# A change to a kernel

A Trainium2 kernel in raw Bass. Each change is traced through the code before it is run; then its result is given, and at the end why.

## The inputs

From the reference program:

~~~python
D_MODEL = 1024
BATCH = 1
SEQ = 512
DEPTH = 2
N_CONV_LAYERS = DEPTH // 2
N_ATTN_LAYERS = DEPTH - N_CONV_LAYERS
N_HEADS = 8
HEAD_DIM = D_MODEL // (2 * N_HEADS)
V_HEAD_DIM = 2 * HEAD_DIM
CONV_WIDTH = 31
FFN_CONV_WIDTH = 3
D_FF = ((8 * D_MODEL // 3 + 255) // 256) * 256
N_BUCKETS = 32
MAX_DISTANCE = 128
MAX_EXACT = N_BUCKETS // 2
Q_BLOCK = 128
EPS = 1e-6
DEPTH_2 = 1
A_HEADS = 8
A_HEAD_DIM = 64
A_WIDTH = A_HEADS * A_HEAD_DIM
IDX_HEADS = 4
IDX_DIM = 64
TOPK_MAX = 256
B_HEADS = 8
B_NOPE_DIM = 64
B_ROPE_DIM = 32
B_QK_DIM = B_NOPE_DIM + B_ROPE_DIM
B_V_DIM = 64
B_WIDTH = B_HEADS * B_V_DIM
Q_LORA = 256
KV_LORA = 128
ROPE_THETA = 10000.0
REL_BUCKETS = 32
REL_MAX_DIST = 128
N_BRANCHES = 2
D_FF_2 = 4 * D_MODEL
NEG_INF = -1e30
IN_SIZES = (A_WIDTH, A_HEAD_DIM, A_HEAD_DIM, IDX_HEADS * IDX_DIM, IDX_DIM, IDX_HEADS,
            Q_LORA, KV_LORA, B_ROPE_DIM, N_BRANCHES * D_MODEL)
D_IN = sum(IN_SIZES)
_drawn_inputs = setup_inputs
def setup_inputs(seed=0):
    out = dict(first_inputs(seed))
    for name, value in second_inputs(seed + 1).items():
        if name != "x":
            out[name + "_2"] = value
    return out
def setup_inputs(seed=0):
    import zlib
    import numpy as np
    out = dict(_drawn_inputs(seed))
    spreads = {}
    factors = {'cm_b1': 4.041,
     'cm_ln_b': 3.046,
     'lam': 3.021,
     'ffn_dwb': 3.052,
     'attn_norm_g_2': 7.311,
     'b_gate_2': 8.0,
     'q_latent_norm_g_2': 8.0,
     'kv_latent_norm_g_2': 8.0,
     'mlp_norm_g_2': 4.028,
     'final_norm_g_2': 2.769}
    for name, (base, spread) in spreads.items():
        noise = np.random.default_rng([zlib.crc32(name.encode()), seed]).standard_normal(out[name].shape)
        drawn = base * np.exp(spread * noise) if base else spread * noise
        out[name] = __import__('jax').numpy.asarray(drawn.astype(out[name].dtype))
    for name, factor in factors.items():
        out[name] = (out[name] * factor).astype(out[name].dtype)
    return out
~~~

## The kernel

This version passes the check below. Parts that the changes do not touch are left out, as marked.

~~~python
import math
from contextlib import ExitStack
import numpy as np
import concourse.bass as bass
from concourse import mybir
F32 = mybir.dt.float32
F32R = mybir.dt.float32r
I32 = mybir.dt.int32
BF16 = mybir.dt.bfloat16
ALU = mybir.AluOpType
ACT = mybir.ActivationFunctionType
AX = mybir.AxisListType
P = 128
S = 512
# ... lines 15 to 18 left out
H = 8
# ... lines 20 to 33 left out
LAST = (6, 7)
# ... lines 35 to 62 left out
C_SC1, C_THR, C_OWN, C_IQ, C_INV, C_COS, C_A, C_B, C_N = 0, 64, 65, 69, 197, 198, 199, 200, 201
# ... lines 64 to 67 left out
def weight_plan():
    plan = []
    def gemm(name, k0, k1, cols):
        for c in cols:
            for i, n in kparts(k1 - k0):
                plan.append((name, k0 + i, n, c, 256))
# ... lines 74 to 93 left out
    plan.append(("w_uv", 0, 1, 0, 512))
    for j in range(4):
        plan.append(("w_uq", 0, 2, 256 * j, 256))
        plan.append(("w_uk", 0, 1, 128 * j, 128))
# ... lines 98 to 106 left out
def turns():
    for unit in (2048.0, 1.0):
        rest, parts = 2 * math.pi, []
        for scale in (2.0 ** 5, 2.0 ** 14, 2.0 ** 23):
            parts.append(math.floor(rest * scale) / scale)
            rest -= parts[-1]
        yield 12582912.0 * unit, parts + [rest]
class Queue:
    def __init__(self, sem):
        self.sem, self.count, self.items, self.met = sem, 0, [], {}
    def wait(self, *tokens):
        for t in tokens:
            if t is not None and self.met.get(id(t[0]), 0) < t[1]:
                self.met[id(t[0])] = t[1]
                self.items.append((None, t[0], t[1]))
    def do(self, fn, waits=(), signal=True):
# ... lines 123 to 125 left out
        self.items.append((fn, self.sem if signal else None, 1))
        return (self.sem, self.count)
    def dma(self, fn, sem, waits=()):
        self.wait(*waits)
        self.items.append((fn, sem, 16))
# ... lines 131 to 138 left out
class Ring:
    def __init__(self, bufs):
        self.bufs, self.free, self.n = bufs, [() for _ in bufs], 0
    def take(self):
        i = self.n % len(self.bufs)
        self.n += 1
        free, self.free[i] = self.free[i], None
        assert free is not None, "a buffer taken before it was left"
        return i, self.bufs[i], free
def program(nc, ins, out, stop=None):
    _, place, NV = vector_places()
    plan = weight_plan()
    ctx = ExitStack()
    with ctx:
# ... lines 153 to 155 left out
        def sb(shape, dt=F32, where=None):
            names[0] += 1
            return (where or ctx).enter_context(nc.sbuf_tensor(f"t{names[0]}", shape, dt))
        T, V, A, G, SP = (Queue(sem(f"s_{x}")) for x in ("pe", "dve", "act", "pool", "sp"))
        banks = [ctx.enter_context(nc.psum_tensor(f"bank{i}", [P, S], F32)) for i in range(8)]
        def act(out_, in_, func, w=(), bias=0.0, scale=1.0, accum=None):
            if accum is None:
                return A.do(lambda e: e.activation(out_, in_, func, bias=bias, scale=scale), w)
            return A.do(lambda e: e.activation(out_, in_, func, bias=bias, scale=scale, accum_out=accum), w)
        def stt(out_, in0, scalar, in1, op0, op1, w=()):
            return V.do(lambda e: e.scalar_tensor_tensor(out=out_, in0=in0, scalar=scalar, in1=in1, op0=op0, op1=op1), w)
        def tt(out_, in0, in1, op, w=(), q=V):
            return q.do(lambda e: e.tensor_tensor(out_, in0, in1, op), w)
        def ts(out_, in0, s1, s2, op0, op1=None, w=(), q=V):
            if op1 is None:
                return q.do(lambda e: e.tensor_scalar(out_, in0, s1, None, op0), w)
            return q.do(lambda e: e.tensor_scalar(out_, in0, s1, s2, op0, op1), w)
        def copy(out_, in_, w=(), q=V):
            return q.do(lambda e: e.tensor_copy(out_, in_), w)
        def recip(out_, in_, w=()):
            return V.do(lambda e: e.reciprocal(out_, in_), w)
        def ttr(out_, in0, in1, scale, start, op0, op1, accum, w=()):
            return V.do(lambda e: e.tensor_tensor_reduce(out_, in0, in1, scale, start, op0, op1, accum), w)
        def mm(out_, lhsT, rhs, start, stop_, w=(), signal=False):
            return T.do(lambda e: e.matmul(out_, lhsT, rhs, start=start, stop=stop_, skip_group_check=True), w, signal)
        def turn(out_, in_, w=(), signal=False):
            return T.do(lambda e: e.transpose(out_, in_, ident[:, :]), w, signal)
        def mm3(out_, l, r, start, stop_, w=(), signal=False):
            mm(out_, l[0], r[0], start, False, w)
            mm(out_, l[0], r[1], False, False)
            return mm(out_, l[1], r[0], False, stop_, (), signal)
# ... lines 187 to 193 left out
        cst = sb([P, C_N])
        tab = sb([P, 40 + 256])
        ones = sb([P, P])
        ident = sb([P, P])
        causal = sb([P, S])
        small = sb([P, 96])
        tmp = Ring([sb([P, S]) for _ in range(4)])
        sq = Ring([sb([P, S]) for _ in range(4)])
        diag = Ring([sb([P, S]) for _ in range(2)])
        steps_t = sb([P, 4, S], BF16)
        steps = Ring([steps_t[:, x, :] for x in range(4)])
# ... lines 205 to 207 left out
        s_in = [sem(f"s_in{i}") for i in range(8)]
        s_out = sem("s_out")
        loads = {}
        def load(dst, src, s, w=()):
            SP.dma(lambda e: e.dma_start(dst, src), s, w)
            loads[id(s)] = loads.get(id(s), 0) + 16
            return (s, loads[id(s)])
        t_vec = load(vec[:, :], ins["vec"], s_in[0])
# ... lines 216 to 224 left out
        t_id0 = G.do(lambda e: e.memset(ident[:, :], 0.0))
        t_id = G.do(lambda e: e.affine_select(out=ident[:, :], in_=ident[:, :], pattern=[[-1, P]],
# ... lines 227 to 231 left out
        for name, _, n, _, c in plan:
            offs.append(at.get(name, 0))
# ... lines 234 to 237 left out
        def fetch():
# ... lines 239 to 242 left out
            src = ins[name][offs[j]:offs[j] + P * n * c].rearrange("(p l) -> p l", p=P)
# ... lines 244 to 279 left out
        def fetch_raw(w=()):
            j = rstate["dma"]
            if j < len(mod_plan):
                l, ch, k = mod_plan[j]
                dst, src = raw[j % NRAW][:, :], ins[f"mod_w{l}"][ch * D + k * P:ch * D + (k + 1) * P, :]
# ... lines 285 to 292 left out
        t_c = load(c_act[:, :], ins["c"], s_in[3])
        for _ in range(NRAW):
            fetch_raw()
        t_x = [load(XT[:, t, :], ins["xT"].rearrange("(t p) s -> p t s", p=P)[:, t, :], s_in[4 + t % 4]) for t in range(4)]
        t_x += [None] * 4
        for t in range(4, DT):
            load(XT[:, t, :], ins["xT"].rearrange("(t p) s -> p t s", p=P)[:, t, :], s_in[t])
            t_x[t] = (s_in[t], 32)
            t_x[t - 4] = (s_in[t], 32)
        t_cst = load(cst[:, :], ins["cst"], s_in[1])
        t_tab = load(tab[:, :], ins["tab"], s_in[2])
        bank_free = {i: () for i in range(8)}
        class Banks:
            def __init__(self, ids):
                self.ids, self.free, self.n = ids, bank_free, 0
            def take(self):
                i = self.ids[self.n % len(self.ids)]
                self.n += 1
                free, self.free[i] = self.free[i], None
                assert free is not None, "a bank taken before it was left"
                return i, banks[i], free
# ... lines 314 to 322 left out
        def gemm(name, X, k0, k1, evac, groups=1):
            for g in range(groups):
                tiles = [acc.take() for _ in range(2)]
                for i, n in kparts(k1 - k0):
# ... lines 327 to 329 left out
                    for q, m in sorted(order, key=lambda x: x[1]) if i + n == k1 - k0 else order:
# ... lines 331 to 333 left out
                        first, last = i + q == 0, i + q == k1 - k0 - 1
                        tok = mm3(bank[:, :], ws, (xh, xl), first, last,
                                  list(tw) + list(tx) + (list(fr) if first else []),
                                  last or (q == n - 1 and m == 1))
                        if last:
# ... lines 339 to 350 left out
        def gemm_pair(name, X, evac):
            tiles = [acc.take() for _ in range(4)]
            for i, n in kparts(DT):
                blocks = [block(name, i, 1 - x) for x in range(2)]
                for q in range(n):
                    xh, xl, tx = X(i + q)
                    for m, (_, bank, fr) in enumerate(tiles):
                        hi, lo, tw, k = blocks[m // 2]
                        c = slice((m % 2) * P, (m % 2 + 1) * P)
                        first, last = i + q == 0, i + q == DT - 1
                        tok = mm3(bank[:, :], (hi[:, q, c], lo[:, q, c]), (xh, xl), first, last,
                                  list(tw) + list(tx) + (list(fr) if first else []), last or q == n - 1)
                        if last:
# ... lines 364 to 370 left out
        def gemm_tok(name, X, width, groups, evac):
            for g in range(groups):
                tiles = [acc.take() for _ in range(2)]
                toks = [None] * 4
                for i, n in kparts(DT):
                    hi, lo, tw, k = block(name, i)
                    for q in range(n):
                        xh, xl, tx = X(i + q)
                        for tb in range(4):
                            c = slice(tb * P, (tb + 1) * P)
                            first, last = i + q == 0, i + q == DT - 1
                            o = 256 * (tb % 2)
                            tok = mm3(tiles[tb // 2][1][:, o:o + width], (xh[:, c], xl[:, c]), (hi[:, q, :], lo[:, q, :]),
                                      first and tb % 2 == 0, last, list(tw) + list(tx) + (list(tiles[tb // 2][2]) if first else []),
                                      last or (q == n - 1 and tb == 3))
                            if last:
                                toks[tb] = tok
                    done_w[k] = tok
                    aside(beside)
                for x, (b, bank, _) in enumerate(tiles):
                    for y in range(2):
                        fr = evac(g, 2 * x + y, bank[:, 256 * y:256 * y + width], [toks[2 * x], toks[2 * x + 1]])
                    acc.free[b] = (fr,)
        class Sums:
# ... lines 395 to 397 left out
            def add(self, tile, toks, square=True, early=False):
                if square:
                    i, s, fr = sq.take()
                    t = act(s[:, :], tile, ACT.Square, list(toks) + list(fr))
                    src, w = s, [t]
                else:
                    t, src, w = None, tile, list(toks)
                if early:
                    if self.i == 0:
                        self.part = diag.take()
                        t2 = copy(self.part[1][:, :], src[:, :], w + list(self.part[2]))
# ... lines 409 to 413 left out
                    if early == "last":
# ... lines 415 to 422 left out
            def pair(self, tile, toks):
                i, s, fr = sq.take()
                t = act(s[:, :], tile, ACT.Square, list(toks) + list(fr))
# ... lines 426 to 429 left out
                i2, s2, t2 = self.half
                t = tt(s2[:, :], s2[:, :], s[:, :], ALU.add, [t, t2], G)
                sq.free[i], sq.free[i2] = (t,), (self.products(s2, [t]),)
                self.half = None
            def products(self, src, w):
                first, last = not self.begun, self.i == self.n
                self.begun = True
                for tb in range(4):
                    self.tok = mm(self.bank[:, tb:tb + 1], src[:, tb * P:(tb + 1) * P], ones[:, 0:1],
                                  first and tb == 0, last, [t_ones] + w + (list(self.fr) if first else []), tb == 3)
                return self.tok
            def begin(self, count, power=True):
                v, r = stat4.take()[1], stat4r.take()[1]
                t = ts(v, self.bank[:, 0:4], 1.0 / count, EPS if power else 0.0, ALU.mult, ALU.add, [self.tok])
# ... lines 444 to 449 left out
                for tb in range(4):
                    td = ts(d[:, tb * P:(tb + 1) * P], ident[:, :], v[:, tb:tb + 1], None, ALU.mult, None, [t, t_id] + list(fr))
                Sums.read = td
                self.d = i, d, td
            def end(self):
                i, d, td = self.d
                b, bank, bfr = spread.take()
                tp = mm(bank[:, :], ones[:, :], d[:, :], True, True, [td, t_ones] + list(bfr), True)
# ... lines 458 to 463 left out
        stat4, stat4r = Ring([cols(4)]), Ring([cols(4)])
# ... lines 465 to 483 left out
        def h_steps(r, gain, bias, gtok, keep=False):
# ... lines 485 to 487 left out
            def low():
# ... lines 489 to 494 left out
                tmp.free[i] = th[t] = (ta, tl)
            for t in range(DT):
                i, b, fr = tmp.take()
# ... lines 498 to 502 left out
                lows.append((t, i, b, ta, tv))
                if len(lows) > 1:
                    low()
                if t < DT - 1:
                    yield
# ... lines 508 to 510 left out
        def add_to_x(Y, ty, r, gain, gtok):
# ... lines 512 to 514 left out
            def add():
                t, i, b, tv = adds.pop(0)
                tx[t] = tt(x_tile(t), x_tile(t), b[:, :], ALU.add, [tv, tx[t]])
                tmp.free[i] = (tx[t],)
# ... lines 519 to 522 left out
            for t in range(DT):
                i, b, fr = tmp.take()
                tv = stt(b[:, :], Y[t], gain[:, t:t + 1], bank[:, :], ALU.mult, ALU.mult, [ty[t], tr, gtok] + list(fr))
                adds.append((t, i, b, tv))
# ... lines 527 to 531 left out
        class Squared:
            def __init__(self, Y, ty):
                self.s, self.Y, self.ty, self.late, self.old = Sums(DT), Y, ty, [], 0
                beside.append(self.steps())
            def add(self, m):
                if m < 6:
                    self.late.append(m)
# ... lines 539 to 542 left out
            def take(self, n):
                for q in [self.late.pop(0) for _ in range(n)]:
                    self.s.add(self.Y[q], [self.ty[q]], early="last" if q == 5 else True)
            def steps(self):
                while True:
                    self.take(self.old)
                    self.old = len(self.late)
                    yield
# ... lines 551 to 562 left out
        def modulation(chunks):
            for l, ch in chunks:
                a = 48 * l + 8 * ch
                for k in range(DT):
                    t = mod_column(l, ch, k)
                    if k < DT - 1:
                        yield
                tmod[l, ch] = tt(modv[:, a:a + 8], modv[:, a:a + 8], vcol("mod_b", a, 8), ALU.add, [t, t_vec])
                yield
# ... lines 572 to 600 left out
        with ExitStack() as ph:
# ... lines 602 to 607 left out
            U = sb([P, DT, PAD + S], F32, ph)
            C = sb([P, DT, S], F32, ph)
            dtap = Ring([sb([P, P], F32, ph) for _ in range(4)])
# ... lines 611 to 633 left out
            def conv_dve(t):
                tc[t] = ts(C[:, t, :], U[:, t, 0:S], vcol("cm_dw", t), vcol("cm_dwb", t), ALU.mult, ALU.add, [tu[t], t_pad, t_vec])
                for k in range(1, CONV):
                    tc[t] = stt(C[:, t, :], U[:, t, k:k + S], vcol("cm_dw", 8 * k + t), C[:, t, :], ALU.mult, ALU.add, [tc[t]])
                    if k % 6 == 0:
                        yield
            def conv_pe(t, then={}):
                b, bank, fr = acc.take()
                for k in range(CONV):
                    i, d, dfr = dtap.take()
                    t0 = act(d[:, :], ident[:, :], ACT.Copy, [t_id, t_vec] + list(dfr), scale=vcol("cm_dw", 8 * k + t))
                    tok = mm(bank[:, :], d[:, :], U[:, t, k:k + S], k == 0, k == CONV - 1, [t0, tu[t], t_pad] + list(fr), True)
# ... lines 646 to 653 left out
            def conv_beside():
                for t in range(DT):
                    if t in CONV_PE:
                        continue
                    while tu[t] is None:
                        yield
                    yield from conv_dve(t)
# ... lines 661 to 664 left out
            for j in range(4):
                beside[:] = [convs, mods] if j < 3 else [convs]
                held = {}
                def evac(m, b, bank, tok, j=j, held=held):
# ... lines 669 to 672 left out
                    i, o, fr = tmp.take()
# ... lines 674 to 676 left out
                    tmp.free[i] = (tu[t],)
# ... lines 678 to 686 left out
            early, last = [t for t in range(DT) if t not in LAST], LAST
# ... lines 688 to 714 left out
            for t in last:
                td[t] = tt(C[:, t, :], C[:, t, :], mu[:, :], ALU.subtract, [tmu, tc[t]])
            spread.free[b] = (td[last[1]],)
            i, o, fr = sq.take()
            t0 = tt(o[:, :], C[:, last[0], :], C[:, last[1], :], ALU.add, [td[x] for x in last] + list(fr))
            eb, ebank, efr = acc.take()
            for tb in range(4):
                te = mm(ebank[:, tb:tb + 1], o[:, tb * P:(tb + 1) * P], ones[:, 0:1], tb == 0, True, [t0] + list(efr), tb == 3)
            sq.free[i] = (te,)
            for t in last:
# ... lines 725 to 727 left out
            tn = ts(neg_g, vcol("cm_ln_g", 0, 8), -1.0, None, ALU.mult, None, [t_vec])
            te = ts(e4, ebank[:, 0:4], 1.0 / D, None, ALU.mult, None, [te])
# ... lines 730 to 733 left out
            t0 = ts(v4, v4, EPS, None, ALU.add, None, [t0])
# ... lines 735 to 737 left out
            for col, t0 in ((r4, t_r), (er4, t_er)):
                i, d, fr = diag.take()
                for tb in range(4):
                    t1 = ts(d[:, tb * P:(tb + 1) * P], ident[:, :], col[:, tb:tb + 1], None, ALU.mult, None, [t0, t_id] + list(fr))
                b, bank, bfr = acc.take()
                tp = mm(bank[:, :], ones[:, :], d[:, :], True, True, [t1, t_ones] + list(bfr), True)
                diag.free[i] = (tp,)
                banks2.append((b, bank, tp))
            (b, rb, tr), (b2, eb_, ter) = banks2
            lows = []
            def low():
                t, i, o, t1, ta = lows.pop(0)
                tv = tt(Hl[:, t, :], o[:, :], Hh[:, t, :].bitcast(F32), ALU.subtract, [ta, t1])
                tmp.free[i] = th[t] = (ta, tv)
            wr = ((T.sem, T.count),)
            for t in range(DT):
                i, o, fr = tmp.take()
# ... lines 755 to 758 left out
                lows.append((t, i, o, t1, ta))
# ... lines 760 to 776 left out
        end = settle()
# ... lines 778 to 781 left out
        def ffn_phase(l, xs, end, also=None):
            with ExitStack() as ph:
                HIDh = sb([P, FIRST_HALF, S], F32R, ph)
                HIDl = sb([P, FIRST_HALF, S], F32R, ph)
                Yt = sb([P, DT, S], F32, ph)
                Y = [Yt[:, t, :] for t in range(DT)]
                if also is not None:
                    work = also(ph, end)
# ... lines 790 to 797 left out
                for part, (a, b) in enumerate(FFN_CHUNKS):
                    hid = [None] * (b - a)
                    for j in range(a // 2, b // 2):
                        parts = {}
                        def evac(m, bk, bank, tok, j=j, parts=parts, a=a, hid=hid):
                            ch = 2 * j + m % 2
                            c = ch if m < 2 else 22 + ch
                            i, o, fr = tmp.take()
                            t0 = act(o[:, :], bank[:, :], ACT.Identity, [tok, t_vec] + list(fr),
                                     bias=vec[:, bcol + c:bcol + c + 1], scale=vec[:, w3 + 88 + c:w3 + 89 + c])
# ... lines 808 to 813 left out
                            else:
                                gi, go, t_g = parts[ch]
                                t3 = tt(o[:, :], o[:, :], go[:, :], ALU.mult, [t2, t_g])
                                tmp.free[gi] = (t3,)
                                hid[ch - a] = split_into(HIDh[:, ch - a, :], HIDl[:, ch - a, :], o[:, :], [t3], None, hid_read)
                                tmp.free[i] = hid[ch - a]
# ... lines 820 to 825 left out
                            ty[m] = act(Y[m], bank[:, :], ACT.Copy, [tok] + list(end))
                        else:
                            ty[m] = tt(Y[m], Y[m], bank[:, :], ALU.add, [tok, ty[m]])
                            ysq.add(m)
                        return (ty[m],)
                    gemm(f"ffn_out{l}", lambda q: (HIDh[:, q, :], HIDl[:, q, :], hid[q]), a, b, evac_y, 4)
                    hid_read = ((T.sem, T.count),)
                beside[:] = []
                all_of(work)
                g, tg = gated_gain(l, 5, 3)
                xs = add_to_x(Y, ty, ysq.s.over_partitions(D), g, tg)
            return xs, settle()
        xs, end = ffn_phase(0, xs, end, lambda ph, end: modulation([(0, 5)] + [(1, ch) for ch in range(6)]))
        rctx.close()
        if stop == "ffn0":
            finish()
            play()
            return
        class Core:
            def __init__(self, stat, score_ids, turn_ids, aT, pr, ahead=0, on_act=False):
                self.ahead, self.on_act = ahead, on_act
                self.stat, self.n, self.pr = stat, 0, pr
                self.sc, self.tr, self.aT, self.flip = Banks(score_ids), Banks(turn_ids), aT, 0
            def col(self):
                self.n += 1
                return self.stat[:, self.n - 1:self.n]
            def scores(self, it):
                N = it["N"]
# ... lines 854 to 860 stand in the diff
                for b, bank, t0 in it["S"]:
                    i, p, pfr = self.pr.take()
                    m, z = self.col(), self.col()
                    t1 = ttr(p[:, 0:N], bank[:, 0:N], it["in1"], -it["scale"], 3e38, ALU.add, ALU.min, m,
                             [t0] + list(it["tin1"]) + list(pfr))
                    self.sc.free[b] = (t1,)
                    t2 = act(p[:, 0:N], p[:, 0:N], ACT.Exp, [t1], bias=m, scale=-1.0, accum=z)
                    it["P"].append((i, p, z, t2))
            def weigh(self, it):
                N = it["N"]
                i, p, z, t = it["P"][0]
                r = self.col()
                if len(it["P"]) == 1:
                    t1 = recip(r, z, [t])
                    if self.on_act:
                        tp = act(p[:, 0:N], p[:, 0:N], ACT.Copy, [t1], scale=r)
                    else:
                        tp = ts(p[:, 0:N], p[:, 0:N], r, None, ALU.mult, None, [t1])
                else:
                    i2, p2, z2, t2 = it["P"][1]
                    r2, n2 = self.col(), self.col()
                    t3 = recip(r2, z2, [t2])
                    t1 = recip(r, z, [t])
                    t4 = ts(n2, r2, it["neg_lam"], None, ALU.mult, None, [t3])
                    t5 = ts(p2[:, 0:N], p2[:, 0:N], n2, None, ALU.mult, None, [t4])
                    tp = stt(p[:, 0:N], p[:, 0:N], r, p2[:, 0:N], ALU.mult, ALU.add, [t1, t5])
                    self.pr.free[i2] = (tp,)
                it["W"] = (i, p, tp)
            def turned(self, it):
                N = it["N"]
                i, p, tp = it["W"]
                b, bank, fr = self.tr.take()
                for kb in range(N // P):
                    tok = turn(bank[:, kb * P:(kb + 1) * P], p[:, kb * P:(kb + 1) * P], [tp, t_id] + list(fr), kb == N // P - 1)
                self.pr.free[i] = (tok,)
                k, a, afr = self.aT.take()
                tc = act(a[:, 0:N], bank[:, 0:N], ACT.Copy, [tok] + list(afr))
                self.tr.free[b] = (tc,)
                it["aT"] = (k, a, tc)
            def values(self, it):
                k, a, tc = it["aT"]
                dst, w = it["dest"]()
                nk = it["N"] // P
                for kb in range(nk):
                    v, tv = it["v"](kb)
                    tok = mm(dst, v, a[:, kb * P:(kb + 1) * P], kb == 0, kb == nk - 1, [tc, tv] + list(w), kb == nk - 1)
                self.aT.free[k] = (tok,)
                it["done"](tok)
            def run(self, items):
                flow, done = [], 0
                for it in items:
                    flow.append(it)
                    self.step(flow, len(flow) - 1)
                    yield
                for x in range(4 + self.ahead):
                    self.step(flow, len(flow) + x)
                    yield
# ... lines 918 to 931 left out
        def bias_tables(tb, tm_, dst, ngroups, qcols, scol, waits, w_dst):
            late = []
            def products():
                m, u, b, bank, fr, i, st, t0 = late.pop(0)
                for x in range(4):
                    g = 4 * u + x
                    for y in range(3):
                        t1 = mm(bank[:, 32 * g:32 * g + 32], st[:, x * P:(x + 1) * P], tb[:, y, :], y == 0, y == 2,
# ... lines 940 to 943 left out
                src = bank[:, :].rearrange("p (j h) -> p h j", h=H)
# ... lines 945 to 947 left out
            for m in range(ngroups // 16):
                if m:
                    yield products()
                b, bank, fr = msc.take()
                for u in range(4):
# ... lines 953 to 955 left out
                    if u:
                        t2 = products()
                        late.append((m, u, b, bank, fr, i, st, t0))
                        if u < 3:
                            yield None
                    else:
                        late.append((m, u, b, bank, fr, i, st, t0))
                        yield None
            yield products()
        def table(at, where, w):
            d = sb([P, H], F32, where)
            t = sb([P, 4 * H], F32, where)
            parts = sb([P, 3, 4 * H], BF16, where)
            t0 = tt(d[:, :], tab[:, at:at + 8], tab[:, at + 8:at + 16], ALU.subtract, [t_tab] + list(w))
            for i in range(4):
                t1 = ts(t[:, 8 * i:8 * i + 8], d[:, :], cst[:, C_OWN + i:C_OWN + i + 1], 8.0, ALU.mult, ALU.mult, [t0, t_cst])
            for y in range(3):
                t1 = copy(parts[:, y, :], t[:, :], [t1])
                if y < 2:
                    t1 = tt(t[:, :], t[:, :], parts[:, y, :], ALU.subtract, [t1])
            return parts, t1
        with ExitStack() as ph:
            Qt = sb([P, DT, S], F32, ph)
            Kt = sb([P, DT, S], F32, ph)
            Vt = sb([P, 4, D], F32, ph)
            Bm = sb([P, H, S], F32, ph)
            aT = Ring([sb([P, S], F32, ph) for _ in range(2)])
            pr = Ring([sb([P, S], F32, ph) for _ in range(4)])
            stat = sb([P, 8 * 4 * 7], F32, ph)
            lamw = sb([P, 64], F32, ph)
            lc = sb([P, 8], F32, ph)
# ... lines 987 to 997 left out
            t_lam = ts(lc[:, 5:6], lc[:, 4:5], -LAMBDA_INIT, None, ALU.add, None, [t3])
            t_sub = ts(lc[:, 6:7], vcol("subln_g"), 1.0 - LAMBDA_INIT, None, ALU.mult, None, [t_vec, t3])
            Tb, t_tb = table(0, ph, end)
            t_bias = [None] * H
            def biases():
                last = None
                for t0 in bias_tables(Tb, t_tb, Bm[:, :, 256:512], 64, cst[:, C_IQ:C_IQ + P],
                                      lambda g: cst[:, C_SC1 + g:C_SC1 + g + 4], [t_cst], end):
                    last = t0
                    yield
                for h in range(H):
                    t0 = ts(Bm[:, h, 0:256], causal[:, 0:256], tab[:, 32 + h:33 + h], 8.0, ALU.add, ALU.mult, [t_causal, t_tab] + list(end))
                    t1 = tt(Bm[:, h, 384:512], Bm[:, h, 384:512], causal[:, 384:512], ALU.add, [t0, last])
                    t_bias[h] = (t0, t1)
                    yield
# ... lines 1013 to 1019 left out
            def evac_v(g, tb, cols_, toks):
                t_v[tb] = act(Vt[:, tb, 256 * g:256 * g + 256], cols_, ACT.Copy, toks + list(end))
# ... lines 1022 to 1030 left out
            core = Core(stat, [2, 3], [4], aT, pr)
            obanks = Banks([5])
            cur = {}
            def diff_item(h, qb):
                N = P * (qb + 1)
# ... lines 1036 to 1045 left out
                return {"N": N, "in1": Bm[:, h, S - N:S], "tin1": t_bias[h], "scale": 0.125, "neg_lam": lc[:, 5:6],
                        "comps": [(Qt[64 * c:64 * c + 64, h, qb * P:(qb + 1) * P], Kt[64 * c:64 * c + 64, h, 0:N],
# ... lines 1048 to 1050 left out
            def close_head(h, b, bank, tok):
# ... lines 1052 to 1056 left out
                yield
# ... lines 1058 to 1060 left out
                yield
                s.begin(P)
                yield
# ... lines 1064 to 1067 left out
            items = core.run(diff_item(h, qb) for h in range(H) for qb in range(4))
# ... lines 1069 to 1085 left out
            for h in range(4, H):
# ... lines 1087 to 1097 left out
        end = settle()
# ... lines 1099 to 1104 left out
        def rotations(ph, end):
            a1, a2, posi = sb([P, S], F32, ph), sb([P, S], F32, ph), sb([P, S], I32, ph)
            t_posi = load(posi[:, :], ins["pos_q"], s_in[3], end)
            R2 = slice(64, P)
            t_pos = copy(a1[R2, :], posi[R2], [t_posi] + list(end))
            t0 = ts(a1[R2, :], a1[R2, :], cst[R2, C_INV:C_INV + 1], None, ALU.mult, None, [t_pos, t_cst])
            for magic, parts in turns():
                yield
                t1 = ts(a2[R2, :], a1[R2, :], 1.0 / (2 * math.pi), magic, ALU.mult, ALU.add, [t0] + list(end))
                t1 = ts(a2[R2, :], a2[R2, :], magic, None, ALU.subtract, None, [t1])
                for c in parts:
                    yield
                    t0 = stt(a1[R2, :], a2[R2, :], -c, a1[R2, :], ALU.mult, ALU.add, [t0, t1])
            yield
            t0 = ts(a1[R2, :], a1[R2, :], PI32, -PI32, ALU.min, ALU.max, [t0])
            yield
            t1 = act(a2[64:96, :], a1[64:96, :], ACT.Abs, [t0])
            t1b = copy(a2[96:P, :], a1[96:P, :], [t0])
            yield
            t0 = ts(a1[R2, :], a2[R2, :], cst[R2, C_A:C_A + 1], cst[R2, C_B:C_B + 1], ALU.mult, ALU.add, [t1, t1b])
            yield
            rope["t"] = act(ROT[R2, :], a1[R2, :], ACT.Sin, [t0])
        xs, end = ffn_phase(1, xs, end, rotations)
        t_rot = rope["t"]
        if stop == "ffn1":
            finish()
            play()
            return
        pending = []
        def late_split(work=None):
            if work:
                pending.append(work)
            else:
                while pending:
                    pending.pop(0)()
# ... lines 1140 to 1146 stand in the diff
            IW = sb([P, 4, 4], F32, ph)
# ... lines 1148 to 1161 stand in the diff
                    i, b, fr = tmp.take()
                    i3, b3, fr3 = tmp.take()
                    t0 = tt(b[64:96, :], bank[64:96, :], ROT[64:96, :], ALU.mult, list(tok) + [t_rot] + list(fr))
                    t1 = tt(b3[64:96, :], bank[96:P, :], ROT[96:P, :], ALU.mult, list(tok) + [t_rot] + list(fr3))
                    t2 = tt(dst[64:96, :], b[64:96, :], b3[64:96, :], ALU.add, [t0, t1] + list(w))
                    tmp.free[i] = tmp.free[i3] = (t2,)
                    return t1, t2
                tz = {}
                xtra = tmp.take()
                def evac(m, b, bank, tok):
                    if m == 3:
                        t1, t2 = rotate(KM[:, 0, :], bank, [tok], list(end))
                        ta = act(IK[0:64, :], bank[0:64, :], ACT.Copy, [tok] + list(end))
                        tz["ik"] = act(IK[64:P, :], bank[0:64, :], ACT.Copy, [tok] + list(end))
                        for x in range(1, 4):
                            t2 = act(KM[64:96, x, :], KM[64:96, 0, :], ACT.Copy, [t2] + list(end))
                        tz["kr"] = t2
                        return (t1, tz["ik"])
                    dst = [CQ[:, 0, :], CQ[:, 1, :], CQ[:, 2, :], None, IQ[:, 0, :], IQ[:, 1, :], AK[:, :], xtra[1][:, :]][m]
                    tz[m] = act(dst, bank[:, :], ACT.Copy, [tok] + list(end if m < 7 else xtra[2]))
                    return (tz[m],)
                tl = [None] * 3
                def latents():
                    for rows, gain, n in (((0, 1), "q_latent_norm_g_2", 256), ((2,), "kv_latent_norm_g_2", P)):
                        sums = Sums(len(rows))
                        for x in rows:
                            sums.add(CQ[:, x, :], [tz[x]])
                            yield
                        sums.begin(n)
                        yield
                        b, bank, tr = sums.end()
                        yield
# ... lines 1194 to 1197 left out
                        yield
                def by_tokens():
                    i, x, _ = xtra
                    b, bank, fr = acc.take()
                    for tb in range(4):
                        tok = turn(bank[:, tb * P:(tb + 1) * P], x[:, tb * P:(tb + 1) * P], [tz[7], t_id] + list(fr), tb == 3)
                    tmp.free[i] = (tok,)
                    src = bank[:, :].rearrange("p (t c) -> p t c", t=4)
                    act(AV[:, :, :], src[:, :, 0:64], ACT.Copy, [tok] + list(end))
                    tz["w"] = act(IW[:, :, :], src[:, :, 64:68], ACT.Copy, [tok] + list(end), scale=0.5)
# ... lines 1208 to 1214 left out
                t_sel = [None] * 4
                dots = Banks([5])
                def best():
                    by_tokens()
                    yield
                    t_sel[0] = act(Msel[:, 0:P], causal[:, S - P:S], ACT.Copy, [t_causal] + list(end))
                    ta = None
                    for qb in range(1, 4):
                        N = P * (qb + 1)
                        sc, wk = SC
                        for h in range(4):
                            b, bank, fr = dots.take()
                            rows = slice(64 * (h % 2), 64 * (h % 2) + 64)
                            t0 = mm(bank[:, 0:N], IQ[rows, h // 2, qb * P:(qb + 1) * P], IK[rows, 0:N], True, True,
                                    [tz[4 + h // 2], tz["ik"]] + list(fr), True)
                            i, p, pfr = tmp.take()
                            t1 = act(p[:, 0:N], bank[:, 0:N], ACT.Relu, [t0] + list(pfr), scale=0.125)
                            dots.free[b] = (t1,)
                            if h == 0:
                                ta = ts(sc[:, 0:N], p[:, 0:N], IW[:, qb, 0:1], None, ALU.mult, None, [t1, tz["w"], ta] + list(end))
                            else:
                                ta = stt(sc[:, 0:N], p[:, 0:N], IW[:, qb, h:h + 1], sc[:, 0:N], ALU.mult, ALU.add, [t1, ta])
                            tmp.free[i] = (ta,)
                            yield
                        ta = tt(sc[:, N - P:N], sc[:, N - P:N], causal[:, S - P:S], ALU.add, [ta, t_causal])
                        src = sc
                        for _ in range(16):
                            i, m8, mfr = mx8.take()
                            t0 = V.do(lambda e, m8=m8, src=src, N=N: e.max(m8[:, :], src[:, 0:N]), [ta])
                            ta = V.do(lambda e, m8=m8, src=src, wk=wk, N=N: e.match_replace(wk[:, 0:N], m8[:, :], src[:, 0:N], -3e38),
                                      [t0] + list(end))
                            mx8.free[i] = (ta,)
                            src = wk
                            yield
                        ta = tt(wk[:, 0:N], sc[:, 0:N], wk[:, 0:N], ALU.not_equal, [ta])
                        ta = t_sel[qb] = ts(Msel[:, QOFF[qb]:QOFF[qb] + N], wk[:, 0:N], 1.0, BIG, ALU.subtract, ALU.mult, [ta] + list(end))
                        yield
                top = best()
                def several(g, n):
                    while True:
                        for _ in range(n):
                            next(g, None)
                        yield
# ... lines 1258 to 1280 left out
                mpr = Ring(SC + [steps_t[:, 0:2, :].rearrange("p x q -> p (x q)").bitcast(F32)])
                core = Core(stat, [0, 1, 2], [3], sq, mpr, 1)
                for x in range(3):
                    mpr.free[x] = (t_sel[3],) + end
# ... lines 1285 to 1290 left out
                def mla_heads(j):
                    wr = [t_iread] + list(qk_read.get(j - 2, ()))
                    got = []
                    hi, lo, tw, k = block("w_uq", 0)
                    for x in range(2):
# ... lines 1296 to 1304 left out
                        got.append([t0, t2, tz["kr"]])
# ... lines 1306 to 1311 left out
                    for x in range(2):
                        t0 = act(KM[0:64, 2 * (j % 2) + x, :], bank[64 * x:64 * x + 64, :], ACT.Copy, [tok] + wr)
                        got[x].append(t0)
                    gen.free[b] = (t0,)
                    return got
                def mla_item(h, qb, toks):
                    N = P * (qb + 1)
                    x = 2 * ((h // 2) % 2) + h % 2
                    def dest():
                        if qb == 0:
                            cur[h] = obanks.take()
                        _, bank, fr = cur[h]
                        return bank[0:64, qb * P:(qb + 1) * P], (fr if qb == 0 else ())
                    def done(tok):
                        late_split()
                        if qb < 3:
                            return
                        qk_read[h // 2] = (tok,)
                        b, bank, _ = cur[h]
                        if h % 2 == 0:
                            pend[h // 2] = diag.take()
                        i, o, fr = pend[h // 2]
                        t0 = act(o[64 * (h % 2):64 * (h % 2) + 64, :], bank[0:64, :], ACT.Copy, [tok] + list(fr))
                        obanks.free[b] = (t0,)
                        if h % 2:
                            late_split(lambda: split_b(h // 2, i, o, t0))
                    return {"N": N, "in1": causal[:, S - N:S], "tin1": [t_causal], "scale": 96.0 ** -0.5,
                            "comps": [(QM[0:96, x, qb * P:(qb + 1) * P], KM[0:96, x, 0:N], toks)],
                            "v": lambda kb: (VB[:, kb, 64 * h:64 * h + 64], t_vb), "dest": dest, "done": done}
                def mla_items():
                    made = {0: mla_heads(0)}
                    for j in range(4):
                        for n in range(8):
                            yield mla_item(2 * j + n // 4, n % 4, made[j][n // 4])
                            if n == 4 and j < 3:
                                made[j + 1] = mla_heads(j + 1)
                all_of(core.run(mla_items()))
                late_split()
# ... lines 1350 to 1366 stand in the diff
                core = Core(stat, [0, 1, 2], [3], sq, pr, 1, True)
# ... lines 1368 to 1374 stand in the diff
                    last = None
                    for m in range(N // 64):
                        for t0 in bias_tables(Tb, t_tb, B[:, :, 64 * m:64 * m + 64], 16, posq[:, qb * P:(qb + 1) * P],
# ... lines 1378 to 1388 stand in the diff
                    diag.free[i] = tya[x][qb]
                def dsa_item(h, qb, cur):
                    N = P * (qb + 1)
                    rows = slice(64 * (h % 2), 64 * (h % 2) + 64)
                    def dest():
                        if h % 4 == 0:
                            cur[h // 4] = obanks.take()
                        _, bank, fr = cur[h // 4]
                        return bank[0:64, (h % 4) * P:(h % 4 + 1) * P], (fr if h % 4 == 0 else ())
                    def done(tok):
                        late_split()
                        if h % 4 < 3:
                            return
                        b, bank, _ = cur[h // 4]
                        i, o, fr = diag.take()
                        ov = o[:, 0:256].rearrange("p (j q) -> p j q", j=2)
                        bv = bank[:, :].rearrange("p (j x q) -> p j x q", j=2, x=2)
                        t0 = act(ov[0:64], bv[0:64, :, 0, :], ACT.Copy, [tok] + list(fr))
# ... lines 1407 to 1413 stand in the diff
                    all_of(biases(0))
                    for qb in range(4):
                        nxt = biases(qb + 1) if qb < 3 else iter(())
                        b2_read.setdefault(qb, [])
                        cur = {}
                        for h in range(H):
                            yield dsa_item(h, qb, cur)
                            for _ in range((qb + 2) + 1 if qb < 3 else 0):
                                next(nxt, None)
                        all_of(nxt)
                        b2_read[qb % 2] = [(V.sem, V.count)]
                all_of(core.run(dsa_items()))
                late_split()
                msc = Banks([5])
            end2 = settle()
            if stop in ("ya", "yb"):
                dbg = sb([P, 4, S], F32, ph)
                hh, ll = (YAh, YAl) if stop == "ya" else (YBh, YBl)
                t0 = tt(dbg[:, :, :], hh.bitcast(F32), ll.bitcast(F32), ALU.add, end2)
                for t in range(4):
                    dst = out.rearrange("(t p) s -> p t s", p=P)[:, t, :]
                    SP.dma(lambda e, dst=dst, t=t: e.dma_start(dst, dbg[:, t, :]), s_out, [t0])
                SP.wait((s_out, 64))
                play()
                return
            with ExitStack() as pg:
                MGh = sb([P, DT, S], F32R, pg)
                MGl = sb([P, DT, S], F32R, pg)
                tmg = [None] * DT
                for j in range(4):
# ... lines 1444 to 1447 left out
                    def evac_b(m, b, bank, tok, j=j):
# ... lines 1449 to 1451 left out
                        tmg[t] = split_into(MGh[:, t, :], MGl[:, t, :], GT[:, t, :], [t3], None, end2)
# ... lines 1453 to 1462 left out
        end = settle()
# ... lines 1464 to 1467 left out
        with ExitStack() as ph:
            HIDh = sb([P, 16, S], F32R, ph)
            HIDl = sb([P, 16, S], F32R, ph)
            make_h(xsq.s.over_partitions(D), vcol("mlp_norm_g_2", 0, 8), None, t_vec)
            hid_read = end
            for part, (a, b) in enumerate(FF2_CHUNKS):
                hid = [None] * 16
                def evac(m, b, bank, tok, hid=hid, hid_read=hid_read):
                    i, o, fr = tmp.take()
                    t0 = act(o[:, :], bank[:, :], ACT.Relu, [tok] + list(fr))
                    t1 = tt(o[:, :], o[:, :], o[:, :], ALU.mult, [t0])
                    tmp.free[i] = hid[m] = split_into(HIDh[:, m, :], HIDl[:, m, :], o[:, :], [t1], None, hid_read)
# ... lines 1480 to 1491 left out
        _, rb, tr = xsq.s.over_partitions(D)
# ... lines 1493 to 1497 left out
def pack(w, blocks):
    parts = []
    for _, k, n, c, width in blocks:
        b = w[k * P:(k + n) * P, c:c + width].reshape(n, P, width)
        parts.append(np.ascontiguousarray(b.transpose(1, 0, 2)).reshape(-1))
    return np.concatenate(parts)
def layout(inputs):
    a = {k: np.asarray(v) for k, v in inputs.items()}
    order, _, _ = vector_places()
    got = {"vec": np.ascontiguousarray(np.concatenate([a[n].reshape(-1, P) for n, _ in order], axis=0).T),
           "cst": constant_table(),
# ... lines 1509 to 1512 left out
    none = np.zeros((1, H), np.float32)
    got["tab"] = np.concatenate(
# ... lines 1515 to 1517 left out
    got["pos_q"] = np.ascontiguousarray(np.broadcast_to(pos[None, :], (P, S)))
    got["pos_k"] = np.ascontiguousarray(np.repeat(pos.reshape(P, 4).T, NB, axis=0))
# ... lines 1520 to 1537 left out
    for l in range(2):
        got[f"mod_w{l}"] = np.ascontiguousarray(a["mod_w"][l].T)
    plan = weight_plan()
    for name in dict.fromkeys(b[0] for b in plan):
        got[name] = pack(w[name], [b for b in plan if b[0] == name])
    return got
def kernel(**inputs):
# ... lines 1545 to 1548 left out
    ins = {n: nc.dram_tensor(f"in_{n}", v.shape, mybir.dt.from_np(v.dtype), kind="ExternalInput").ap()
           for n, v in arrays.items()}
    out = nc.dram_tensor("out", (D, S), F32, kind="ExternalOutput").ap()
    program(nc, ins, out)
    r = _run(nc, [{f"in_{n}": v for n, v in arrays.items()}], core_ids=[0])
    return np.ascontiguousarray(np.asarray(r.results[0]["out"]).T)[None]
~~~

## The check

Each version is built for the chip and then run in the instruction-level simulator with its race detector on. The run must end, and the outputs must be finite and agree with the reference within bounds. A version can fail by a data race, a semaphore race, a deadlock, NaN or inf, wrong values, a read of memory that it has not written, or a refusal by the build. The simulator fills memory that was never written with NaN and refuses most reads of bytes that still belong to an earlier tile.

## Change 1, to the kernel above

~~~diff
--- before.py
+++ after.py
@@ -854,7 +854,10 @@
                 it["S"] = []
                 for l, r, toks in it["comps"]:
                     b, bank, fr = self.sc.take()
-                    it["S"].append((b, bank, mm(bank[:, 0:N], l, r, True, True, list(toks) + list(fr), True)))
+                    if "mask" in it:
+                        ml, mr, mtoks = it["mask"]
+                        mm(bank[:, 0:N], ml, mr, True, False, list(mtoks) + list(fr))
+                    it["S"].append((b, bank, mm(bank[:, 0:N], l, r, "mask" not in it, True, list(toks) + list(fr), True)))
             def soft(self, it):
                 N = it["N"]
                 it["P"] = []
@@ -1140,7 +1143,10 @@
         QOFF = [0, 128, 384, 768]
         with ExitStack() as ph:
             GT = sb([P, 16, S], F32, ph)
-            Msel = sb([P, 1280], F32, ph)
+            Msel = sb([P, 1280], BF16, ph)
+            identb = sb([P, P], BF16, ph)
+            posq = sb([P, S], F32, ph)
+            sc2 = cst[:, C_IQ:C_IQ + P]
             AK = sb([P, S], F32, ph)
             AV = sb([P, 4, 64], F32, ph)
             AQ = sb([P, 4, S], F32, ph)
@@ -1148,14 +1154,25 @@
             pr = Ring([sb([P, S], F32, ph) for _ in range(2)])
             YBh, YBl, YAh, YAl = Hh[:, 0:4, :], Hl[:, 0:4, :], Hh[:, 4:8, :], Hl[:, 4:8, :]
             make_h(xs.over_partitions(D), vcol("attn_norm_g_2", 0, 8), None, t_vec)
+            t_idb = copy(identb[:, :], ident[:, :], [t_id] + list(end))
+            i, x, fr = tmp.take()
+            t_pqi = load(x[:, :].bitcast(I32), ins["pos_q"], s_in[3], fr)
+            i2, x2, fr = tmp.take()
+            t_pki = load(x2[:, 0:P].bitcast(I32), ins["pos_k"], s_in[1], fr)
+            t_pq = copy(posq[:, :], x[:, :].bitcast(I32), [t_pqi] + list(end))
+            t0 = copy(sc2[:, :], x2[:, 0:P].bitcast(I32), [t_pki] + list(end))
+            t_sc2 = ts(sc2[:, :], sc2[:, :], cst[:, C_THR:C_THR + 1], None, ALU.add, None, [t0])
+            tmp.free[i], tmp.free[i2] = (t_pq,), (t0,)
+            Tb, t_tb = table(16, ph, end)
             with ExitStack() as pm:
                 QM = sb([P, 4, S], F32, pm)
                 KM = sb([P, 4, S], F32, pm)
                 VB = sb([P, 4, S], F32, pm)
                 CQh = sb([P, 3, S], F32R, pm)
                 CQl = sb([P, 3, S], F32R, pm)
-                stat = sb([P, 8 * 4 * 3], F32, pm)
-                mx8 = Ring([sb([P, 8], F32, pm) for _ in range(2)])
+                extra = steps_t[:, 2, :].bitcast(F32)
+                stat = extra[:, 0:96]
+                mx8 = Ring([extra[:, 96:104], extra[:, 104:112]])
                 IQ, IK, CQ = QM[:, 0:2, :], QM[:, 2, :], VB
                 SC = [b[:, :] for b in pr.bufs[:2]]
                 def rotate(dst, bank, tok, w):
@@ -1350,17 +1367,7 @@
             end2 = settle()
             with ExitStack() as pa:
                 B2 = [sb([P, H, S], F32, pa) for _ in range(2)]
-                posq = sb([P, S], F32, pa)
-                sc2 = sb([P, P], F32, pa)
                 stat = sb([P, 8 * 4 * 3], F32, pa)
-                posqi = B2[0][:, 0, :].bitcast(I32)
-                poski = B2[0][:, 1, 0:P].bitcast(I32)
-                t_pqi = load(posqi, ins["pos_q"], s_in[3], end2)
-                t_pki = load(poski, ins["pos_k"], s_in[1], end2)
-                t_pq = copy(posq[:, :], posqi, [t_pqi] + list(end2))
-                t0 = copy(sc2[:, :], poski, [t_pki] + list(end2))
-                t_sc2 = ts(sc2[:, :], sc2[:, :], cst[:, C_THR:C_THR + 1], None, ALU.add, None, [t0])
-                Tb, t_tb = table(16, pa, end2)
                 pr = Ring(SC + [ROT])
                 for x in range(3):
                     pr.free[x] = end2
@@ -1368,7 +1375,7 @@
                 obanks = Banks([6, 7])
                 msc = Banks([4, 5])
                 tya = [[None] * 4, [None] * 4]
-                ready_b, b2_read = {}, {0: [t_sc2], 1: [t_sc2]}
+                ready_b, b2_read = {}, {0: list(end2), 1: list(end2)}
                 def biases(qb):
                     N = P * (qb + 1)
                     B = B2[qb % 2]
@@ -1378,11 +1385,7 @@
                                               lambda g, m=m: sc2[:, 16 * m + g:16 * m + g + 4], [t_pq, t_sc2], b2_read[qb % 2]):
                             last = t0 or last
                             yield
-                    got = []
-                    for h in range(H):
-                        got.append(tt(B[:, h, 0:N], B[:, h, 0:N], Msel[:, QOFF[qb]:QOFF[qb] + N], ALU.add, [last, t_sel[qb]]))
-                        yield
-                    ready_b[qb] = got
+                    ready_b[qb] = last
                 def split_a(x, qb, i, ov, w):
                     c, q = slice(2 * x, 2 * x + 2), slice(qb * P, (qb + 1) * P)
                     tya[x][qb] = split_into(YAh[:, c, q], YAl[:, c, q], ov, w, None, y_wr)
@@ -1407,7 +1410,8 @@
                         t1 = act(ov[64:P], bv[0:64, :, 1, :], ACT.Copy, [tok])
                         obanks.free[b] = (t1,)
                         late_split(lambda: split_a(h // 4, qb, i, ov, [t0, t1]))
-                    return {"N": N, "in1": B2[qb % 2][:, h, 0:N], "tin1": [ready_b[qb][h]], "scale": 0.125,
+                    return {"N": N, "in1": B2[qb % 2][:, h, 0:N], "tin1": [ready_b[qb]], "scale": 0.125,
+                            "mask": (identb[:, :], Msel[:, QOFF[qb]:QOFF[qb] + N], [t_sel[qb], t_idb]),
                             "comps": [(AQ[rows, h // 2, qb * P:(qb + 1) * P], AK[rows, 0:N], [taq[h // 2], tz[6]])],
                             "v": lambda kb: (AV[:, kb, :], tz["w"]), "dest": dest, "done": done}
                 def dsa_items():
~~~

### Trace

**1. The diff, hunk by hunk.**
- `Core.scores`: with `"mask" in it`, an extra matmul (`start=True, stop=False`) precedes the score matmul in the same bank, and the score matmul then has `start=False`.
- Allocations: `Msel` becomes BF16. `identb` and `posq` are new in `ph`, and `sc2` is now a view of `cst` columns 69 to 196.
- After `make_h`: `identb` copy, two loads through `tmp` slots on `s_in[3]` and `s_in[1]`, `posq`, `sc2` and `table(16, ph, end)`.
- `pm`: `stat` and `mx8` become views of `steps_t[:, 2, :]`.
- `pa`: the old `posq`, `sc2`, loads and table go. `b2_read` starts at `list(end2)`.
- `biases`: the eight `Msel` adds go, and `ready_b[qb] = last`.
- `dsa_item`: one token in `tin1`, plus a `mask` entry.

**2. Mask matmul.** Is it legal, and does it give the same sum? `identb` and `Msel` are both BF16, on 128 partitions, with output `bank[:, 0:N]` and N at most 512 fp32, one bank. The mask matmul clears the bits and writes. The Trainium skill's PSUM page says that a matmul without the first flag adds where the bit is set, so Q·K adds onto the mask over the same 128 partitions and N columns. No other group shares the bank. The mask waits on `list(mtoks) + list(fr)`, with `[t_sel[qb], t_idb]` covering both operands. The identity is exact in BF16. An unselected entry is `(0-1)*BIG`, a selected one is 0. BF16 rounding of a huge negative does not matter, since it exponentiates to zero. `ttr` computes (bank + in1) times `-scale`, so moving the mask from `in1` to the bank keeps the value. MLA items have no `mask` and keep `start=True`.

**3. `sc2` inside `cst`.** Does it overwrite something live? C_IQ = 69 and 69 + 128 = 197 = C_INV, so THR (64), OWN (65 to 68) and INV (197) survive. The IQ columns are printed as read only by the first attention's `biases`. The copy waits on `[t_pki] + list(end)`, a later settle. The last read is 16·7 + 12 + 4 = 128, the exact width. Closed by `list(end)`.

**4. Loads through `tmp`.** `fr` of each slot comes from `make_h`, whose `tmp.free[i] = th[t] = (ta, tl)` covers the slot's users. SP waits on that, the copies wait on the loads, and `tmp.free[i], tmp.free[i2] = (t_pq,), (t0,)` returns the slots before `xtra` is taken. `s_in[3]` printed: 16 for `c`, 32 for `posi`, now 48. The `posi` wait lies before the settle that precedes these loads. Each token depends only on work emitted earlier, so SP has no cycle. `pos_k` is 128 by 128 with NB = 32, as in the old load.

**5. Table and closures.** `table(16, ph, end)` uses `C_OWN`, which is intact. The old `Tb` has no reader left. `t_pq` is written under the same name before `biases` runs.

**6. Space.** Per partition in `pm`: −2560 (`Msel`), +256 (`identb`), +2048 (`posq`), +352 (table), −384 (`stat`), −64 (`mx8`), a net −352. `pa` also shrinks. Closed.

**7. `stat` and `mx8` in the steps.** 512 BF16 make 256 fp32: columns 0 to 95, 96 to 103 and 104 to 111 are disjoint. MLA takes three columns for each of 32 items, 96. The third `mpr` buffer is `steps_t[:, 0:2, :]`, slots 0 and 1, disjoint from slot 2. The first `e.max` follows `ta`, which has waited on `end`. Entry is ordered; exit is the next question.

**8. `ready_b`.** The removed adds waited on `last`; now `ttr` waits on it through `tin1`. The same token guarded the same bytes. At qb 0, `biases(1)` yields 4 × 4 = 16 times against 24 calls of `next`, and `all_of(nxt)` finishes any rest.

**9. Waits that leave with the removed block.** The old copies `posq` and `sc2` carried `list(end2)`, so `t_pq` and `t_sc2` could not be met before MLA settled. `bias_tables` receives `[t_pq, t_sc2]` as `waits` and `b2_read[qb % 2]` as `w_dst`. The new `list(end2)` enters only as `w_dst`, the guard on destination B2. The tokens in `waits` now date from before MLA.

Which writes depended on `waits`? The step tiles `st`, taken from `steps`, whose writing lines are left out. First attention makes 4 × 4 = 16 takes, so the ring stands at slot 0 again if nothing else takes from it. Its `free` tokens are those of the first attention; no printed line sets `steps.free` to `end2`.

**10. What can still use slot 0?** MLA takes `mpr` buffers in turn: item 29 takes index 29 mod 3 = 2, the buffer over slots 0 and 1. Items 30 and 31 take 0 and 1, so no later take waits for the transpose of item 29. Its reader is the PE's `turn(bank..., p...)`. Slot 2 additionally holds `stat`, read by VectorE and ScalarE up to item 31. `pr.free[x] = end2` guards only SC and ROT.

**11. Could queue order close it?** If one engine both writes steps and finished the last `split_b`, it has waited through ScalarE for the final `values` on the PE, and every earlier transpose is then done. The engine of `split_into` and that of the step writes are in left-out lines, as is `settle`. If they differ, or Pool writes the steps without having split, `[t_pq, t_sc2]` orders nothing against the transpose of item 29. The printed waits do not close it.

**12. Weighing.** Values, space, operand rules and the PSUM flags come out sound, and no cycle appears. One gap remains: step-tile writes lose the settle after MLA while `steps_t` still serves as `mpr[2]` and `stat`. An unseen engine choice could hide it, so this is possible rather than certain. The likeliest failure, if any, is a write by the first `bias_tables` trip racing MLA's last reads of `steps_t`.

Verdict before the run: it fails with a data race (chance of passing: 44 in 100).

### Result

The version passed the check.

## Why change 1 passed

A near version was refused by the build:

~~~text
AssertionError: ran out of SBUF while allocating tensor t87 (dt.float32r[128, 3, 512]); need 6144B, have 5984B (base=223360, top=229344)
  line 1555, in kernel: program(nc, ins, out)
  line 1172, in program: CQl = sb([P, 3, S], F32R, pm)
  line 158, in sb: return (where or ctx).enter_context(nc.sbuf_tensor(f"t{names[0]}", shape, dt))
~~~

From that version to this one:

~~~diff
--- before.py
+++ after.py
@@ -1147,5 +1147,5 @@
             identb = sb([P, P], BF16, ph)
             posq = sb([P, S], F32, ph)
-            sc2 = sb([P, P], F32, ph)
+            sc2 = cst[:, C_IQ:C_IQ + P]
             AK = sb([P, S], F32, ph)
             AV = sb([P, 4, 64], F32, ph)
@@ -1171,6 +1171,7 @@
                 CQh = sb([P, 3, S], F32R, pm)
                 CQl = sb([P, 3, S], F32R, pm)
-                stat = sb([P, 8 * 4 * 3], F32, pm)
-                mx8 = Ring([sb([P, 8], F32, pm) for _ in range(2)])
+                extra = steps_t[:, 2, :].bitcast(F32)
+                stat = extra[:, 0:96]
+                mx8 = Ring([extra[:, 96:104], extra[:, 104:112]])
                 IQ, IK, CQ = QM[:, 0:2, :], QM[:, 2, :], VB
                 SC = [b[:, :] for b in pr.bufs[:2]]
~~~

The tightest place is SBUF in `pm`, and the decisive rule is the builder's: every tile must fit the partition.

Against the passing kernel, `Msel` gives back 2560 bytes. `identb` adds 256, `posq` 2048 and the `table` tiles 352. That is 96 bytes more before `pm` opens. Making `stat` (384) and `mx8` (64) views of `steps_t[:, 2, :]` returns 448, a net 352 fewer.

The near version kept `sc2` as its own 512-byte tile and kept the 448 bytes in `pm`. Its message reads `need 6144B, have 5984B`, a shortfall of 160 at `CQl`. `sc2 = cst[:, C_IQ:C_IQ + P]` alone would leave 6496, hence 352 after `CQl`, too little for `stat` and `mx8`. The second edit is needed as well.

Both views reuse bytes that the printed lines guard at entry. Columns 69 to 196 of `cst` stop before `C_INV` and are rewritten only after `list(end)`. Columns 0 to 111 of `extra` lie outside `steps_t[:, 0:2, :]`, which `mpr` holds. The first `e.max` follows `ta`, which has waited on `list(end)`.

At exit, the simulator with its race detector reported nothing between MLA's reads of `steps_t` and the later step writes. The engine of those writes is not printed, and this run settles nothing about a chip.

The trace in hindsight. Step 12 and the verdict went wrong. Step 9 is right that `t_pq` and `t_sc2` no longer carry `end2`, and the count in step 10 is right. Step 11 then says "The printed waits do not close it", and step 12 turns that into the forecast, though step 11 itself names a case in which queue order closes it. It was assumed without evidence that the step writes sit on an engine with no such order.

The printed code gave reason to lean the other way. `done` queues `split_b`, the final `late_split()` runs it, and its input `t0` waits on `tok`, the last PE product. PE matmuls complete in program order, as the Trainium skill states, so a VectorE or ScalarE that took part in the split has passed the transpose of item 29. `low()` in the printed normalisation does its subtraction on the default `q=V`, which points to VectorE; `split_into` is not printed. A Pool writer stays open, and so does a VectorE writer if the split does not use VectorE.

Step 6 is right, with a sound delta of −352, but it missed that both aliases are needed for it.

To carry over. When tiles move to an outer scope, add the bytes per partition against the passing version and check that each alias is both needed and free at entry and exit. When a wait is dropped, ask which engine's own queue already orders the access before forecasting a race.
